# A change to a kernel

A Trainium2 kernel in Tile for eight cores. Each change is traced through the code before it is run; then its result is given, and at the end why.

## The inputs

From the reference program:

~~~python
D_MODEL = 1024
BATCH = 1
SEQ = 128
DEPTH = 2
DEC_BATCH = 1
DEC_SEQ = 512
PAST_LEN = 128
GRID_W = 64
A_HEAD = 64
A_WIDTH = D_MODEL
A_HEADS = A_WIDTH // A_HEAD
A_DECAY_RANK = 64
A_ICLR_RANK = 64
A_GATE_RANK = 128
A_COLS = 3 * A_WIDTH + 2 * A_DECAY_RANK + 2 * A_ICLR_RANK + A_GATE_RANK
POOL_WINDOWS = (2, 4, 8, 16)
B_GROUPS = len(POOL_WINDOWS)
B_WIDTH = D_MODEL // 2
B_GROUP = B_WIDTH // B_GROUPS
C_WIDTH = D_MODEL // 2
C_CONV = 31
IN_COLS = A_COLS + B_WIDTH + 2 * C_WIDTH + 3 * D_MODEL
P_HEADS = 8
P_KEYS = 128
P_EXPERTS = P_KEYS * P_KEYS
P_QDIM = 256
P_HALF = P_QDIM // 2
P_TOPK = 16
P_CHUNK = 128
EPS = 1e-6
GN_EPS = 64e-5
LN_EPS = 1e-5
kernel_name = 'hybrid_rwkv7_pool_conformer_peer_dit'
~~~

The reference program's inputs, by name, type and shape, before any split over the cores:

~~~text
x_prompt: bfloat16 [1, 128, 1024]
x_sample: bfloat16 [1, 512, 1024]
state_rwkv: bfloat16 [1, 2, 2, 16, 64, 64]
c: bfloat16 [1, 1024]
c_ctx: bfloat16 [1024]
ada_w: bfloat16 [2, 1024, 6144]
ada_b: bfloat16 [2, 6144]
norm1_g: bfloat16 [2, 1024]
norm2_g: bfloat16 [2, 1024]
w_in: bfloat16 [2, 1024, 8064]
shift_mu: bfloat16 [2, 3456]
decay_w0: bfloat16 [2, 2, 1024]
decay_w2: bfloat16 [2, 2, 64, 1024]
iclr_a0: bfloat16 [2, 2, 1024]
iclr_a2: bfloat16 [2, 2, 64, 1024]
gate_g2: bfloat16 [2, 128, 1024]
k_k: bfloat16 [2, 1024]
k_a: bfloat16 [2, 1024]
r_k: bfloat16 [2, 16, 64]
gn_g: bfloat16 [2, 1024]
gn_b: bfloat16 [2, 1024]
w_a_out: bfloat16 [2, 1024, 1024]
pool_w: bfloat16 [2, 4, 128, 128]
pool_b: bfloat16 [2, 4, 128]
pool_scale: bfloat16 [2, 512]
w_b_out: bfloat16 [2, 512, 1024]
conv_w: bfloat16 [2, 31, 512]
conv_b: bfloat16 [2, 512]
cln_g: bfloat16 [2, 512]
cln_b: bfloat16 [2, 512]
w_c_out: bfloat16 [2, 512, 1024]
w_out: bfloat16 [2, 1024, 1024]
peer_wq: bfloat16 [2, 1024, 2048]
peer_keys: bfloat16 [2, 8, 2, 128, 128]
peer_u: bfloat16 [2, 16384, 1024]
peer_v: bfloat16 [2, 16384, 1024]
final_g: bfloat16 [1024]
~~~

## The kernel

This version passes the check below. Parts that the changes do not touch are left out, as marked.

~~~python
import contextlib
import numpy as np
import ml_dtypes
import concourse.bass as bass
from concourse import mybir
from concourse.kernels.custom_comms.mesh import tile_mesh_allgather_device, tile_mesh_alltoall_device
A = mybir.ActivationFunctionType
ALU = mybir.AluOpType
F32 = mybir.dt.float32
BF = mybir.dt.bfloat16
U32 = mybir.dt.uint32
PSUM = bass.MemoryType.PSUM
GROUPS = [list(range(8))]
AX = ("core_a", "core_b", "hbm")
W = 642
PC = 514
CP0 = [0, 128, 256, 384, PC]
HALF_C = 0.5 * float(np.exp(-0.5))
L = 2
DBG = None
def input_shard_spec():
    return {
# ... lines 23 to 44 left out
def _tables():
    i = np.arange(64)
    fwd_s = (i[:, None] < i[None, :]).astype(np.float32)
    fwd_i = (i[:, None] <= i[None, :]).astype(np.float32)
    bwd_s, bwd_i = fwd_s.T.copy(), fwd_i.T.copy()
    t = {}
    for d, (s, inc) in enumerate([(fwd_s, fwd_i), (bwd_s, bwd_i)]):
        np_ = np.concatenate([s, inc], axis=1)
        np_ = np.concatenate([np_, np_], axis=0)
        t["mnp%d" % d] = np_
        l = np.concatenate([s.T, s.T], axis=0)
        t["ml%d" % d] = l
    for lv in range(6):
        b = 1 << lv
        m = ((i[:, None] // (2 * b) == i[None, :] // (2 * b)) & (i[:, None] % (2 * b) >= b) & (i[None, :] % (2 * b) < b)).astype(np.float32)
        for d, mm in ((0, m), (1, m.T)):
            mm = mm + np.eye(64, dtype=np.float32)
            t["mg%d%d" % (d, lv)] = np.concatenate([mm, mm], axis=0)
    p = np.arange(128)
    t["ident"] = np.eye(128, dtype=np.float32)
    t["ii"] = np.concatenate([np.eye(64), np.eye(64)], axis=0).astype(np.float32)
    t["bd"] = (p[:, None] // 64 == p[None, :] // 64).astype(np.float32)
    t["iota"] = np.tile(np.arange(128, dtype=np.float32)[None, :], (128, 1))
    out = {}
    off = 0
    cols = []
    for k, v in t.items():
        v = v.astype(np.float32)
        out[k] = (off, v.shape[1])
        off += v.shape[1]
        cols.append(v)
    return out, np.concatenate(cols, axis=1)
def _avg_tables():
    res = np.zeros((8, 128, 296), np.float32)
    for c in range(8):
        w = (2, 4, 8, 16)[c // 2]
        for ln in (8, 128):
            idx = np.arange(ln)
            lo = np.clip(idx - w // 2, 0, ln)
            hi = np.clip(idx - w // 2 + w, 0, ln)
            m = np.zeros((ln, ln), np.float32)
            for i in range(ln):
                m[lo[i]:hi[i], i] = 1.0
                m[i, i] -= hi[i] - lo[i]
            inv = 1.0 / (hi - lo).astype(np.float32)
            if ln == 8:
                for b in range(4):
                    res[c, :64, b * 8:b * 8 + 8] = m[2 * b]
                    res[c, 64:, b * 8:b * 8 + 8] = m[2 * b + 1]
                res[c, :, 32:40] = inv
            else:
                res[c, :, 40:168] = m
                res[c, :, 168:296] = inv
    return res
PEE = mybir.EngineType.PE
ACTE = mybir.EngineType.Activation
LNEXP = "natural_log_exp_and_others"
class K:
    pass
def kernel(tc, ins, outs):
    nc = tc.nc
    k = K()
    k.tc, k.nc, k.ins, k.outs = tc, nc, ins, outs
    with (
        tc.tile_pool(name="cst", bufs=1) as k.cst,
        tc.tile_pool(name="wts", bufs=1) as k.wts,
        tc.tile_pool(name="com", bufs=1) as k.com,
        tc.tile_pool(name="psA", bufs=2, space=PSUM) as k.psA,
        tc.tile_pool(name="psB", bufs=2, space=PSUM) as k.psB,
    ):
        _body(k)
def dbg(k, name, ap, shape):
    if DBG is None:
        return
    t = k.nc.dram_tensor("dbg_" + name, list(shape), ap.dtype)
    DBG.append("dbg_" + name)
    k.nc.sync.dma_start(out=t[tuple(slice(None) for _ in shape)], in_=ap)
def ps2(k, name):
    return k.psA.tile([128, 1024], F32, name=name, tag="psA")
def ps1(k, name, tag="psB"):
    return k.psB.tile([128, 512], F32, name=name, tag=tag)
def psb(k, name, tag="psB"):
    return k.psB.tile([128, 1024], BF, name=name, tag=tag)
def gate(k, dst, src):
    k.nc.gpsimd.tensor_copy(dst, src)
@contextlib.contextmanager
def phase(k, name):
    with k.tc.tile_pool(name=name + "1", bufs=1) as k.wk1, k.tc.tile_pool(name=name + "2", bufs=2) as k.wk2:
        yield
def _body(k):
    nc = k.nc
    k.pid = nc.sync.partition_id()
    with phase(k, "set"):
        _setup(k)
    for l in range(L):
        k.S = k.sc[l]
        h1 = _norm_mod(k, 0)
        hT = k.com.tile([128, 8, 8, 80], BF, name="hT")
        tile_mesh_allgather_device(k.tc, hT[:], h1[:], "R p k t -> S p R k t", replica_groups=GROUPS)
        if l == 0:
            _vec_dma(k)
        with phase(k, "mix%d" % l):
            h2 = _mix(k, l, hT)
        with phase(k, "peer%d" % l), k.tc.manual_schedule(engines={mybir.EngineType.PE}):
            _peer(k, l, h2)
    with phase(k, "fin"):
        _final(k)
def _setup(k):
    nc, ins = k.nc, k.ins
    offs, tab = _tables()
    ctab = nc.inline_tensor(tab.astype(ml_dtypes.bfloat16), name="ctab")
    atab = nc.inline_tensor(_avg_tables().astype(np.float32), name="atab")
    cb = k.cst.tile([128, tab.shape[1]], BF, name="cb")
    nc.scalar.dma_start(out=cb[:], in_=ctab[:, :])
    def c_b(nm):
        o, n = offs[nm]
        return cb[:, o:o + n]
    k.idf = k.cst.tile([128, 128], F32, name="idf")
    nc.vector.tensor_copy(k.idf[:], c_b("ident"))
    k.c_b = c_b
    k.avg = k.cst.tile([128, 296], F32, name="avg")
    nc.sync.dma_start(out=k.avg[:], in_=atab[bass.ds(k.pid, 1), :, :].rearrange("o p n -> p (o n)"))
    k.avm = k.cst.tile([128, 32, 64], BF, name="avm")
    nc.vector.tensor_tensor(out=k.avm[:], in0=c_b("ii").unsqueeze(1).to_broadcast([128, 32, 64]),
                            in1=k.avg[:, 0:32].unsqueeze(2).to_broadcast([128, 32, 64]), op=ALU.mult)
    k.avp = k.cst.tile([128, 128], BF, name="avp")
    nc.vector.tensor_copy(k.avp[:], k.avg[:, 40:168])
    k.ones_b = k.cst.tile([128, 128], BF, name="ones_b")
    nc.vector.memset(k.ones_b[:], 1.0 / 1024.0)
    k.ones_c = k.cst.tile([128, 128], F32, name="ones_c")
    nc.vector.memset(k.ones_c[:], 1.0 / 512.0)
    k.bdg = k.cst.tile([128, 128], BF, name="bdg")
    nc.vector.tensor_scalar(out=k.bdg[:], in0=c_b("bd"), scalar1=1.0 / 64.0, scalar2=None, op0=ALU.mult)
    k.cen = k.cst.tile([128, 128], BF, name="cen")
    nc.vector.tensor_tensor(out=k.cen[:], in0=c_b("ident"), in1=k.bdg[:], op=ALU.subtract)
    k.zero = k.cst.tile([128, 320], BF, name="zero")
    nc.vector.memset(k.zero[:], 0.0)
    k.smask = []
    for d in range(2):
        sm = k.cst.tile([128, W], BF, name="smask%d" % d)
        nc.vector.memset(sm[:], 1.0)
        e = 0 if d == 0 else 63
        nc.vector.memset(sm[:, e:e + 449:64], 0.0)
        nc.vector.memset(sm[:, PC + e:PC + e + 65:64], 0.0)
        nc.vector.memset(sm[:, 512:514], 0.0)
        k.smask.append(sm)
    bias = k.cst.tile([128, 8], F32, name="bias")
    for i, v in enumerate([1e-6, 64e-5, 1e-5, 15.0 * float(np.log(2.0))]):
        nc.vector.memset(bias[:, i:i + 1], v)
    k.eps, k.gneps, k.lneps, k.b15 = (bias[:, i:i + 1] for i in range(4))
    k.xT = k.cst.tile([128, 8, 80], F32, name="xT")
    xin = k.wk1.tile([80, 1024], BF, name="xin")
    nc.scalar.dma_start(out=xin[0:64, :], in_=ins["x_sample"][0, :, :])
    nc.scalar.dma_start(out=xin[64:80, :], in_=ins["x_prompt"][0, :, :])
    for g in range(2):
        pt = psb(k, "pt")
        for j in range(4):
            kt = 4 * g + j
            nc.tensor.transpose(pt[:, j * 80:(j + 1) * 80], xin[:, kt * 128:(kt + 1) * 128], c_b("ident")[0:80, 0:80])
        nc.vector.tensor_copy(k.xT[:, 4 * g:4 * g + 4, :], pt[:, 0:320].rearrange("p (k t) -> p k t", k=4))
    k.st_out = k.cst.tile([64, L, 2, 2, 64], BF, name="st_out")
    _cond(k)
    k.vec, k.sc = [None] * L, [None] * L
    _prep_layer(k, 0, k.wk1.tile([128, 8, 768], BF, name="aw"))
def _prep_layer(k, l, aw):
    ml = _mods(k, l, aw)
    k.sc[l] = _scales(k, l, ml)
    if l == 0:
        _load_win(k, 0)
def _cond(k):
    nc, ins = k.nc, k.ins
    ci = k.wk1.tile([68, 128], BF, name="ci")
# ... lines 217 to 222 left out
    pt = psb(k, "pt")
    nc.tensor.transpose(pt[:, 0:68], ci[:], k.c_b("ident")[0:68, 0:68])
    cT = k.cst.tile([128, 68], F32, name="cT")
    nc.vector.tensor_copy(cT[:], pt[:, 0:68])
    th = k.wk1.tile([128, 16], F32, name="cth")
    nc.scalar.activation(th[:], cT[:, 0:16], A.Tanh, scale=0.5)
    nc.vector.tensor_scalar(out=th[:], in0=th[:], scalar1=0.5, scalar2=0.5, op0=ALU.mult, op1=ALU.add)
    nc.vector.tensor_mul(th[:], th[:], cT[:, 0:16])
    hl = k.cst.tile([128, 8, 2, 2], BF, name="chl")
    thv = th[:].rearrange("p (n k) -> p k n", n=2)
    nc.vector.tensor_copy(hl[:, :, 0, :], thv)
    nc.vector.tensor_tensor(out=hl[:, :, 1, :], in0=thv, in1=hl[:, :, 0, :], op=ALU.subtract)
    k.abT, k.hl, k.cT = cT[:, 16:28], hl, cT
def _mods(k, l, aw):
    nc, ins = k.nc, k.ins
    nc.sync.dma_start(out=aw[:], in_=ins["ada_w"][l, :, :].rearrange("(k p) n -> p k n", p=128))
    pm = ps1(k, "pm")
    for j in range(6):
        for kt in range(8):
            nc.tensor.matmul(pm[:, j * 4:j * 4 + 4], aw[:, kt, j * 128:(j + 1) * 128], k.hl[:, kt, :, :], start=kt == 0, stop=kt == 7)
    sm = k.cst.tile([128, 6, 4], F32, name="msum")
    nc.vector.tensor_copy(sm[:], pm[:, 0:24].rearrange("p (j n) -> p j n", n=4))
    ms = k.cst.tile([128, 6, 2], F32, name="ms%d" % l)
    nc.vector.tensor_add(ms[:], sm[:, :, 0:2], sm[:, :, 2:4])
    nc.vector.tensor_add(ms[:], ms[:], k.abT[:, l * 6:l * 6 + 6].unsqueeze(2).to_broadcast([128, 6, 2]))
    k.ms0 = ms
    mr = k.cst.tile([128, 8, 6, 2], F32, name="mr%d" % l)
    tile_mesh_allgather_device(k.tc, mr[:], ms[:], "R p j n -> S p R j n", replica_groups=GROUPS)
    return mr
def _scales(k, l, mr):
    nc, v = k.nc, k.cT
    f = mr[:].rearrange("p r j n -> p (r j) n")
    S = [f[:, m * 8:(m + 1) * 8, :] for m in range(6)]
    for m, o in ((1, 28 + 8 * l), (4, 44 + 8 * l)):
        nc.vector.scalar_tensor_tensor(out=S[m], in0=S[m], scalar=1.0, in1=v[:, o:o + 8].unsqueeze(2).to_broadcast([128, 8, 2]),
                                       op0=ALU.add, op1=ALU.mult)
    return S
def _vec_dma(k):
    nc, ins, pid = k.nc, k.ins, k.pid
    rw = k.com.tile([96, 128], BF, name="rw")
# ... lines 263 to 283 left out
def _vec_fin(k):
    nc = k.nc
    pt = psb(k, "pt")
    nc.tensor.transpose(pt[:, 0:96], k.rw[:], k.c_b("ident")[0:96, 0:96])
    v = k.cst.tile([128, L, 124], F32, name="vec")
    for c0, p0, b, a in ((0, 0, 2, 3), (6, 12, 2, 2), (10, 20, 6, 1), (32, 32, 4, 4), (56, 64, 1, 15), (71, 94, 1, 1)):
        nc.vector.tensor_copy(v[:, :, c0:c0 + b * a].rearrange("p l (b a) -> p l b a", b=b),
                              pt[:, p0:p0 + 2 * a * b].rearrange("p (b l a) -> p l b a", b=b, l=2))
    ts = nc.vector.tensor_scalar
    ts(out=v[:, :, 96:102], in0=v[:, :, 0:6], scalar1=0.5, scalar2=None, op0=ALU.mult)
    ts(out=v[:, :, 0:6], in0=v[:, :, 0:6], scalar1=-1.0, scalar2=1.0, op0=ALU.mult, op1=ALU.add)
    ts(out=v[:, :, 6:10], in0=v[:, :, 6:10], scalar1=0.5, scalar2=None, op0=ALU.mult)
    ts(out=v[:, :, 102:103], in0=v[:, :, 11:12], scalar1=0.5, scalar2=None, op0=ALU.mult)
    ts(out=v[:, :, 103:104], in0=v[:, :, 11:12], scalar1=-0.5, scalar2=1.0, op0=ALU.mult, op1=ALU.add)
    nc.vector.tensor_mul(v[:, :, 104:108], v[:, :, 32:36], v[:, :, 36:40])
    ts(out=v[:, :, 108:124], in0=v[:, :, 56:72], scalar1=0.5, scalar2=None, op0=ALU.mult)
    k.vec = [v[:, l, :] for l in range(L)]
def _rstd(k, preload=True):
    nc = k.nc
    sq = k.com.tile([128, 8, 80], F32, name="nsq")
    sqb = k.com.tile([128, 8, 80], BF, name="sqb", tag="h")
    nc.scalar.activation(sqb[:], k.xT[:], A.Square)
    if preload:
        nc.scalar.preload_act_table_set(LNEXP)
    pn = ps1(k, "pn")
    for kt in range(8):
        nc.tensor.matmul(pn[:, 0:80], k.ones_b[:], sqb[:, kt, :], start=kt == 0, stop=kt == 7)
    r = k.com.tile([128, 80], F32, name="nr")
    nc.scalar.activation(r[:], pn[:, 0:80], A.Ln, bias=k.eps)
    nc.scalar.activation(r[:], r[:], A.Exp, scale=-0.5)
    nc.vector.tensor_mul(sq[:], k.xT[:], r[:].unsqueeze(1).to_broadcast([128, 8, 80]))
    return sq
GRP = ((0, 64), (64, 80))
def _mod_op(k, out, in0, m, op, lo=0, hi=80):
    for n, (a, b) in enumerate(GRP):
        a, b = max(a, lo), min(b, hi)
        if a < b:
            k.nc.vector.tensor_tensor(out=out[:, :, a - lo:b - lo], in0=in0[:, :, a - lo:b - lo],
                                      in1=k.S[m][:, :, n:n + 1].to_broadcast([128, 8, b - a]), op=op)
def _norm_mod(k, m0):
    with k.tc.manual_schedule(engines={ACTE}):
        xn = _rstd(k, m0 == 0)
    _mod_op(k, xn, xn, m0 + 1, ALU.mult)
    h = k.com.tile([128, 8, 80], BF, name="h")
    _mod_op(k, h, xn, m0, ALU.add)
    return h
def _load_win(k, l, after=None):
    nc, ins, pid = k.nc, k.ins, k.pid
    win = k.wts.tile([128, 8, 1664], BF, name="win", tag="win")
    if after is not None:
        gate(k, win[0:1, 0, 0:1664:64], after)
    wi = ins["w_in"]
    def ld(dst, c0, n, dyn=0):
        src = wi[l, :, bass.ds(pid * dyn + c0, n)] if dyn else wi[l, :, c0:c0 + n]
        nc.sync.dma_start(out=win[:, :, dst:dst + n], in_=src.rearrange("(k p) n -> p k n", p=128))
    for i in range(3):
        ld(384 + 16 * i, 3072 + 128 * i, 16, 16)
    for i in (1, 0, 2):
        if l == 0 and i == 0:
            gate(k, win[0:1, 0, 0:128:16], k.ms0[0:1, 0:4, :].rearrange("p a b -> p (a b)"))
            gate(k, win[0:1, 0, 256:384:16], k.ms0[0:1, 0:4, :].rearrange("p a b -> p (a b)"))
        ld(i * 128, i * 1024, 128, 128)
    k.win = win
    if l:
        _load_win_b(k, l)
def _load_win_b(k, l, h1=None):
    nc, ins, pid, win = k.nc, k.ins, k.pid, k.win
    wi = ins["w_in"]
    if h1 is not None:
        gate(k, win[0:1, 0, 768:1664:64], h1[0:1, 7, 66:80])
    def ld(dst, c0, n, dyn):
        nc.sync.dma_start(out=win[:, :, dst:dst + n], in_=wi[l, :, bass.ds(pid * dyn + c0, n)].rearrange("(k p) n -> p k n", p=128))
# ... lines 356 to 360 left out
    w2 = k.com.tile([128, 2, 128], BF, name="w2l")
    nc.sync.dma_start(out=w2[:, 0, :], in_=ins["decay_w2"][l, :, :, :].rearrange("d r n -> (d r) n"))
    nc.sync.dma_start(out=w2[:, 1, :], in_=ins["iclr_a2"][l, :, :, :].rearrange("d r n -> (d r) n"))
    g2 = k.com.tile([128, 128], BF, name="g2l")
    nc.sync.dma_start(out=g2[:], in_=ins["gate_g2"][l, :, :])
    st = k.com.tile([128, 2, 64], BF, name="stl")
    nc.sync.dma_start(out=st[:], in_=ins["state_rwkv"][0, l, :, :, :, :].rearrange("d h v k -> (h v) d k"))
    k.w2, k.g2, k.stl = w2, g2, st
def _load_late(k, l, lor):
    nc, ins = k.nc, k.ins
    pw = k.com.tile([128, 8, 128], BF, name="poolw")
    nc.sync.dma_start(out=pw[64:128, :, :], in_=ins["pool_w"][l, :, :, :].rearrange("g (a p) n -> p (g a) n", p=64))
    k.pw = pw
    late = k.wts.tile([128, 26624], BF, name="late", tag="late")
    k.wa = late[:, 0:8192].rearrange("p (r n) -> p r n", r=8)
# ... lines 376 to 384 left out
    wq = k.com.tile([128, 8, 256], BF, name="wqs")
    nc.sync.dma_start(out=wq[:], in_=ins["peer_wq"][l, :, :].rearrange("(k p) n -> p k n", p=128))
    kr = k.com.tile([128, 2, 128], BF, name="kraw")
    nc.sync.dma_start(out=kr[:], in_=ins["peer_keys"][l, 0, :, :, :].rearrange("a n q -> n a q"))
    k.wq, k.kr = wq, kr
def _ut(k, l, j):
    nc, ins = k.nc, k.ins
    ur = k.wk2.tile([128, 1024], BF, name="ur", bufs=3)
    nc.sync.dma_start(out=ur[:], in_=ins["peer_u"][l, j * 128:(j + 1) * 128, :])
    pt = psb(k, "ptu", "psC")
    for kt in range(8):
        nc.tensor.transpose(pt[:, kt * 128:(kt + 1) * 128], ur[:, kt * 128:(kt + 1) * 128], k.c_b("ident"))
    ut = k.wk2.tile([128, 8, 128], BF, name="ut", bufs=3)
    nc.scalar.copy(ut[:], pt[:].rearrange("p (k e) -> p k e", k=8))
    return ut
NU = 13
def _ut_early(k, l, js):
    nc = k.nc
    for j in js:
        if j >= NU:
            break
        ur = k.wk1.tile([128, 1024], BF, name="ure%d" % j, tag=("d_npm", "d_mqm", "d_Rh", "d_ar")[j % 4])
        nc.sync.dma_start(out=ur[:], in_=k.ins["peer_u"][l, j * 128:(j + 1) * 128, :])
        k.urs[j] = ur
def _ut_turn(k, l, js):
    nc = k.nc
    for j in js:
        pt = psb(k, "ptu", "psC")
        for kt in range(8):
            nc.tensor.transpose(pt[:, kt * 128:(kt + 1) * 128], k.urs[j][:, kt * 128:(kt + 1) * 128], k.c_b("ident"))
        nc.scalar.copy(k.utp[:, j], pt[:].rearrange("p (k e) -> p k e", k=8))
        _ut_early(k, l, (j + 4,))
def _proj(k, hT, c0, name, n=128):
    nc = k.nc
    pp = ps2(k, name)
    for kt in range(8):
        nc.tensor.matmul(pp[0:n, 0:512], k.win[:, kt, c0:c0 + n], hT[:, :, kt, 0:64], start=kt == 0, stop=kt == 7)
    for kt in range(8):
        nc.tensor.matmul(pp[0:n, 512:640], k.win[:, kt, c0:c0 + n], hT[:, :, kt, 64:80], start=kt == 0, stop=kt == 7)
    return pp
def sp(ap):
    return ((ap[:, 0:512], 0, 512), (ap[:, 512:640], PC, 128))
def _lo(k, hT):
    nc = k.nc
    ls = k.wk1.tile([48, 8, 80], BF, name="los", tag="sgu")
    lr = k.wk1.tile([128, 3, 640], BF, name="lor", tag="d_X")
    pp = ps2(k, "plo")
    for a, b, o, w in ((0, 64, 0, 512), (64, 80, 512, 128)):
        for kt in range(8):
            nc.tensor.matmul(pp[0:48, o:o + w], k.win[:, kt, 384:432], hT[:, :, kt, a:b], start=kt == 0, stop=kt == 7)
        nc.scalar.copy(ls[:, :, a:b], pp[0:48, o:o + w].rearrange("p (s t) -> p s t", s=8))
    tile_mesh_allgather_device(k.tc, lr[:], ls[:].rearrange("p s t -> p (s t)"), "R (i p) f -> S (R p) i f", sizes=dict(p=16), replica_groups=GROUPS)
    k.ls = ls
    return lr
def _mix(k, l, hT):
    nc = k.nc
    if l == 0:
        aw = k.wts.tile([128, 8, 768], BF, name="aw1", tag="late")
# ... lines 443 to 445 left out
    TW = lambda nm, dt=BF: wk1.tile([128, W], dt, name=nm)
    def shifted(i, nm):
        pad = wk2.tile([128, W + 2], BF, name="pad")
# ... lines 449 to 451 left out
        if i < 3:
            pp = _proj(k, hT, i * 128, "pp")
            nc.scalar.copy(pad[:, 1:513], pp[:, 0:512])
            nc.scalar.copy(pad[:, 515:643], pp[:, 512:640])
        else:
            src = lor[:, i - 3, :].rearrange("p (s t) -> p s t", s=8)
            nc.gpsimd.tensor_copy(pad[:, 1:513].rearrange("p (s t) -> p s t", s=8), src[:, :, 0:64])
            nc.gpsimd.tensor_copy(pad[:, 515:643].rearrange("p (s t) -> p s t", s=8), src[:, :, 64:80])
        t1 = wk1.tile([128, W], BF, name="sh1", tag="E0")
        tt(out=t1[:], in0=pad[:, 0:W], in1=pad[:, 2:W + 2], op=ALU.add)
        t2 = wk1.tile([128, W], BF, name="sh2", tag="E1")
# ... lines 463 to 465 left out
        return xa
    with k.tc.manual_schedule(engines={mybir.EngineType.PE}):
        lor = _lo(k, hT)
        if l == 0:
# ... lines 470 to 482 left out
    sq = wk1.tile([128, W], BF, name="tmpb")
    tt(out=sq[:], in0=kkr[:], in1=kkr[:], op=ALU.mult)
    pk = ps2(k, "pk")
    ssq = wk1.tile([128, W], F32, name="tmpf")
    for a, o, n in sp(pk):
        nc.tensor.matmul(a, k.c_b("bd"), sq[:, o:o + n], start=True, stop=True)
        ts(out=ssq[:, o:o + n], in0=a, scalar1=1e-24, scalar2=None, op0=ALU.max)
        act(ssq[:, o:o + n], ssq[:, o:o + n], A.Ln, scale=float(2.0 ** 30))
# ... lines 491 to 498 left out
    vtok = wk1.tile([128, 5, 128], BF, name="vtok")
    pt = psb(k, "pt")
    for cp in range(5):
        nc.tensor.transpose(pt[:, cp * 128:(cp + 1) * 128], vx[:, CP0[cp]:CP0[cp] + 128], k.c_b("ident"))
    nc.scalar.copy(vtok[:], pt[:, 0:640].rearrange("p (c n) -> p c n", c=5))
    glo = shifted(5, "glo")
# ... lines 505 to 508 left out
    for a, o, n in sp(pg):
        nc.tensor.matmul(a, k.g2[:], glo[:, o:o + n], start=True, stop=True)
        nc.scalar.copy(gx[:, o:o + n], a)
    kds = TW("kds")
    yacc = wk1.tile([128, 640], F32, name="yacc")
    yb16 = wk1.tile([128, 640], BF, name="yb16", tag="kkr")
    def prep(d, B):
        ds = slice(d * 64, (d + 1) * 64)
        pz = ps2(k, "pz")
        lt = wk1.tile([128, W], F32, name="tmpf")
        nc.vector.memset(lt[:, 512:514], 0.0)
        for a, o, n in sp(pz):
            nc.tensor.matmul(a, k.w2[ds, 0, :], wlo[ds, o:o + n], start=True, stop=True)
            act(lt[:, o:o + n], a, A.Tanh, scale=0.5, bias=v[:, 6 + d:7 + d])
        ts(out=lt[:], in0=lt[:], scalar1=1.0, scalar2=None, op0=ALU.add)
        F = wk1.tile([128, W], F32, name="Fc")
        if d == 0:
            nc.vector.tensor_tensor_scan(F[:], k.smask[0][:], lt[:], 0.0, ALU.mult, ALU.add)
        else:
            nc.vector.tensor_tensor_scan(F[:, ::-1], k.smask[1][:, ::-1], lt[:, ::-1], 0.0, ALU.mult, ALU.add)
        tt(out=lt[:], in0=F[:], in1=lt[:], op=ALU.subtract)
# ... lines 530 to 535 left out
        wc = wk1.tile([128, 10], F32, name="wcol%d" % d)
        e = 63 if d == 0 else 0
        act(wc[:, 0:8], F[:, e:e + 449:64], A.Exp, scale=-HALF_C)
        act(wc[:, 8:10], F[:, PC + e:PC + e + 65:64], A.Exp, scale=-HALF_C)
        pa = ps2(k, "pa")
        at = wk1.tile([128, W], BF, name="tmpb")
        nc.vector.memset(at[:, 512:514], 0.0)
        for a, o, n in sp(pa):
            nc.tensor.matmul(a, k.w2[ds, 1, :], alo[ds, o:o + n], start=True, stop=True)
            act(at[:, o:o + n], a, A.Tanh, scale=0.5, bias=v[:, 8 + d:9 + d])
        kd = TW("kd")
        ts(out=kd[:], in0=at[:], scalar1=v[:, 102:103], scalar2=v[:, 103:104], op0=ALU.mult, op1=ALU.add)
        tt(out=kd[:], in0=kd[:], in1=kx[:], op=ALU.mult)
        if d == 0:
            nc.gpsimd.tensor_copy(kds[:], kd[:])
        else:
            tt(out=kds[:], in0=kds[:], in1=kd[:], op=ALU.add)
        ts(out=at[:], in0=at[:], scalar1=0.5, scalar2=0.5, op0=ALU.mult, op1=ALU.add)
# ... lines 554 to 571 left out
    def bonus():
        pr = wk1.tile([128, W], BF, name="E0")
        ts(out=pr[:], in0=rx[:], scalar1=v[:, 12:13], scalar2=None, op0=ALU.mult)
        tt(out=pr[:], in0=pr[:], in1=kds[:], op=ALU.mult)
        bv = wk1.tile([128, 640], BF, name="bvv", tag="E1")
        for o, y, n in ((0, 0, 512), (PC, 512, 128)):
            pb = ps1(k, "pbn", "psC")
            nc.tensor.matmul(pb[:, 0:n], k.c_b("bd"), pr[:, o:o + n], start=True, stop=True)
            tt(out=bv[:, y:y + n], in0=vx[:, o:o + n], in1=pb[:, 0:n], op=ALU.mult)
        return bv
    bv = bonus()
    gxg = wk1.tile([128, 640], BF, name="gxg", tag="kd")
    bg = wk1.tile([128, 640], BF, name="bgb", tag="E2")
# ... lines 585 to 588 left out
    def gn():
        y = yb16
        dm = k.com.tile([128, 2], F32, name="dum")
# ... lines 592 to 594 left out
        ysq = wk1.tile([128, 640], BF, name="y_q", tag="d_btok")
        for o, n in ((0, 512), (512, 128)):
            nc.tensor.matmul(pm[:, o:o + n], k.cen[:], y[:, o:o + n], start=True, stop=True)
            act(ysq[:, o:o + n], pm[:, o:o + n], A.Square)
        pv = ps2(k, "pvr")
        rs = wk1.tile([128, 640], BF, name="rsb", tag="d_ktok")
        lnv = wk1.tile([128, 640], F32, name="lnv", tag="tmpf")
        for o, n in ((0, 512), (512, 128)):
            nc.tensor.matmul(pv[:, o:o + n], k.bdg[:], ysq[:, o:o + n], start=True, stop=True)
            act(lnv[:, o:o + n], pv[:, o:o + n], A.Ln, bias=k.gneps)
            act(rs[:, o:o + n], lnv[:, o:o + n], A.Exp, scale=-0.5)
        tt(out=rs[:], in0=rs[:], in1=gxg[:], op=ALU.mult)
        yn = wk1.tile([128, 640], BF, name="y_n", tag="alo")
        tt(out=yn[:], in0=pm[:, 0:640], in1=rs[:], op=ALU.mult)
        ya = wk1.tile([128, 8, 80], BF, name="ya", tag="kk")
        for o, n, s0, s1 in ((0, 512, 0, 64), (512, 128, 64, 80)):
            tt(out=ya[:, :, s0:s1], in0=yn[:, o:o + n].rearrange("p (s t) -> p s t", s=8),
               in1=bg[:, o:o + n].rearrange("p (s t) -> p s t", s=8), op=ALU.add)
        return ya
    with k.tc.manual_schedule(engines={ACTE, PEE}):
        ya = gn()
    k.utp = k.wts.tile([128, NU, 8, 128], BF, name="utp", tag="win")
    k.urs = {}
    yr = wk1.tile([128, 8, 80], BF, name="yr", tag="wlo")
    tile_mesh_alltoall_device(k.tc, yr[:], ya[:], replica_groups=GROUPS)
    with k.tc.manual_schedule(engines={PEE}):
        _ut_early(k, l, range(4))
        _ut_turn(k, l, range(4))
        _merge(k, l, yr)
        h2 = _norm_mod(k, 3)
        _ut_turn(k, l, range(7, NU))
    return h2
def v5(ps):
    return ps[:].rearrange("p (b n) -> p b n", b=2)[:, :, 0:320].rearrange("p b (c t) -> p b c t", c=5)
def _dir_tiles(k, d):
    spec = dict(be=[W], ka=[W], ar=[2, W], npm=[5, 2, 2, 64], mqm=[5, 2, 2, 64], X=[5, 2, 2, 64], Rh=[5, 2, 2, 64],
                btok=[5, 128], ktok=[5, 128], Ln=[5, 2, 64], c1=[5, 2, 64], rr=[5, 2, 64], s_s=[11, 64], s_p=[3, 64], z0=[1280])
    spec2 = dict(T0=[5, 2, 64], T1=[5, 2, 64], Tt0=[5, 2, 64], Tt1=[5, 2, 64], At=[5, 2, 64], NI=[5, 2, 64])
    B = {}
    def view(ap, sh):
        if len(sh) == 1:
            return ap
        names = "abcd"[:len(sh)]
        return ap.rearrange("p (%s) -> p %s" % (" ".join(names), " ".join(names)), **dict(zip(names, sh)))
    if d == 0:
        for n, sh in list(spec.items()) + list(spec2.items()):
            B[n] = view(k.wk1.tile([128, int(np.prod(sh))], BF, name="d_" + n)[:], sh)
    else:
        r1 = k.wts.tile([128, 13312], BF, name="r1", tag="win")
        r2 = k.com.tile([128, 5120], BF, name="r2", tag="hT")
        for reg, sp_, lim in ((r1, spec, 13312), (r2, spec2, 5120)):
            o = 0
            for n, sh in sp_.items():
                sz = int(np.prod(sh))
                if o + sz > lim:
                    B[n] = view(k.wk1.tile([128, sz], BF, name="e_" + n)[:], sh)
# ... lines 651 to 655 left out
def _rwkv_dir(k, l, d, ar, be, ka, vtok, wc, yacc, B, yb16):
    nc = k.nc
    wk1, wk2 = k.wk1, k.wk2
    tt, stt = nc.vector.tensor_tensor, nc.vector.scalar_tensor_tensor
    mm = lambda o, a, b, start=True, stop=True: nc.tensor.matmul(o, a, b, start=start, stop=stop)
    H = lambda i: slice(i * 64, (i + 1) * 64)
    he = [(h, e) for h in range(2) for e in range(2)]
    ident = k.c_b("ident")
    npm = B["npm"]
    mqm = B["mqm"]
    for dst, src in ((npm, be), (mqm, ka)):
        for c0, cn in ((0, 4), (4, 1)):
# ... lines 668 to 673 left out
            if dst is mqm:
                nc.scalar.copy(dst[:, c0:c0 + cn].rearrange("p c h a t -> p h c (a t)"), ps[:].rearrange("p (h c n) -> p h c n", h=2, c=4)[:, :, 0:cn, :])
                nc.gpsimd.tensor_tensor(out=dst[:, c0:c0 + cn].rearrange("p c h a t -> p (c h) (a t)"), in0=dst[:, c0:c0 + cn].rearrange("p c h a t -> p (c h) (a t)"),
                                        in1=k.c_b("mnp%d" % d).unsqueeze(1).to_broadcast([128, 2 * cn, 128]), op=ALU.mult)
                continue
            tt(out=dst[:, c0:c0 + cn].rearrange("p c h a t -> p h c (a t)"),
               in0=ps[:].rearrange("p (h c n) -> p h c n", h=2, c=4)[:, :, 0:cn, :],
               in1=k.c_b("mnp%d" % d).unsqueeze(1).unsqueeze(1).to_broadcast([128, 2, cn, 128]), op=ALU.mult)
    yield 1
    Ln = B["Ln"]
    ps = ps2(k, "pnl")
    for cp in range(5):
        for h, e in he:
            o = CP0[cp] + e * 64
            mm(ps[H(e), h * 512 + cp * 64:h * 512 + cp * 64 + 64], ar[H(h), 0, o:o + 64], be[H(h), o:o + 64])
    tt(out=Ln.rearrange("p c h t -> p h c t"), in0=v5(ps), in1=k.c_b("ml%d" % d).unsqueeze(1).unsqueeze(1).to_broadcast([128, 2, 5, 64]), op=ALU.mult)
    yield 1
    X = B["X"]
# ... lines 692 to 694 left out
    for i in range(3):
        pt = psb(k, "pt")
        for cp in range(5):
            o = CP0[cp]
            src = (ar[:, 0, o:o + 128], be[:, o:o + 128], ka[:, o:o + 128])[i]
            nc.tensor.transpose(pt[:, cp * 128:(cp + 1) * 128], src, ident)
        if i == 0:
            nc.scalar.copy(Rh[:, :, :, 0, :], pt[:, 0:640].rearrange("p (c h n) -> p c h n", c=5, h=2))
        else:
            nc.scalar.copy((btok if i == 1 else ktok), pt[:, 0:640].rearrange("p (c n) -> p c n", c=5))
    yield 1
    pmv = ps2(k, "pmv")
# ... lines 707 to 710 left out
    nc.scalar.copy(Rh[:, 4, :, 1, :], pmv[:, 512:640].rearrange("p (h n) -> p h n", h=2))
    ml = lambda dd, lv: k.c_b("mg%d%d" % (dd, lv)).unsqueeze(1).to_broadcast([128, 10, 64])
    f10 = lambda t: t.rearrange("p c h n -> p (c h) n")
    iib = k.c_b("ii").unsqueeze(1).to_broadcast([128, 10, 64])
    T, Tt, At, NI = B["T0"], B["Tt0"], B["At"], B["NI"]
    tt(out=f10(NI), in0=npm[:, :, :, 0, :].rearrange("p c h n -> p (c h) n"), in1=iib, op=ALU.add)
# ... lines 717 to 720 left out
    def prod(lhs, rhs, nm):
        ps = ps2(k, nm)
        for cp in range(5):
            for h, e in he:
                mm(ps[H(e), cp * 128 + h * 64:cp * 128 + h * 64 + 64], lhs[H(e), cp, h, :], rhs[H(e), cp, h, :])
        return ps[:, 0:640].rearrange("p (c n) -> p c n", c=10)
    for lv in range(1, 6):
# ... lines 728 to 733 left out
        if lv < 5:
            ps = prod(Tt, At, "pT")
            T = B["T%d" % (lv % 2)]
# ... lines 737 to 749 left out
    for e in range(2):
        mm(pc[:, e * 512:e * 512 + 320], ident, k.c_b("ii").unsqueeze(1).to_broadcast([128, 5, 64]), start=True, stop=False)
    for cp in range(5):
        for h, e in he:
# ... lines 754 to 758 left out
    for e in range(2):
        mm(pz[:, e * 512:e * 512 + 320], k.zero[:, 0:128], k.zero[:, 0:320], start=True, stop=False)
    for cp in range(5):
        for h, e in he:
# ... lines 763 to 765 left out
    tt(out=z0.rearrange("p (c e) n -> p e c n", e=2), in0=v5(pz),
       in1=wc[:].rearrange("p (c e) -> p e c", e=2).unsqueeze(3).to_broadcast([128, 2, 5, 64]), op=ALU.mult)
    order_s = list(range(8)) if d == 0 else list(range(7, -1, -1))
    order_p = [8, 9] if d == 0 else [9, 8]
    sin = {}
    s0 = psb(k, "pt")
    for h in range(2):
        nc.tensor.transpose(s0[H(h), 0:64], k.stl[H(h), d, :], ident[H(h), H(h)])
    s_s = B["s_s"]
    s_p = B["s_p"]
# ... lines 776 to 779 left out
    for chain, order, i in steps:
        c = order[i]
        sin[c] = chain[:, i, :]
        if chain is s_s and i == 7:
            continue
        ps = ps1(k, "pst")
        for h in range(2):
            mm(ps[H(h), 0:64], c1[H(h), c // 2, c % 2, :], chain[H(h), i, :])
# ... lines 788 to 792 left out
    for e in range(2):
        mm(prr[:, e * 512:e * 512 + 256], ident, ar[:, 1, 0:512].rearrange("p (c e t) -> p c e t", c=4, e=2)[:, :, e, :], start=True, stop=False)
        mm(prr[:, e * 512 + 256:e * 512 + 320], ident, ar[:, 1, PC + e * 64:PC + e * 64 + 64], start=False, stop=False)
    for cp in range(5):
        for h, e in he:
# ... lines 798 to 800 left out
    py = ps2(k, "py")
    for cp in range(5):
        for h, e in he:
            oc = slice(e * 512 + cp * 64, e * 512 + cp * 64 + 64)
            mm(py[H(h), oc], vtok[H(e), cp, h * 64:h * 64 + 64], mqm[H(e), cp, h, 1, :], start=True, stop=False)
            mm(py[H(h), oc], X[H(e), cp, h, 1, :], npm[H(e), cp, h, 1, :], start=False, stop=True)
    yv = yacc[:].rearrange("p (c e t) -> p e c t", c=5, e=2)
    if d == 0:
        nc.scalar.copy(yv, v5(py))
    else:
        tt(out=yv, in0=yv, in1=v5(py), op=ALU.add)
    yield 1
    fin = k.psA.tile([128, 2048], BF, name="pf", tag="psA")
    for h in range(2):
        nc.tensor.transpose(fin[0:64, h * 1024:h * 1024 + 64], s_p[H(h), 2, :], ident[H(h), H(h)])
    nc.scalar.copy(k.st_out[:, l, d, :, :], fin[0:64, :].rearrange("p (h n) -> p h n", h=2)[:, :, 0:64])
    yield 1
    pys = ps2(k, "pys")
    for c in order_p + order_s:
        for h in range(2):
            mm(pys[H(h), c * 64:c * 64 + 64], sin[c][H(h), :], rr[H(h), c // 2, c % 2, :])
    tt(out=yacc[:] if d == 0 else yb16[:], in0=yacc[:], in1=pys[:, 0:640], op=ALU.add)
def _proj2(k, hT, c0, n=128):
    nc = k.nc
    out = []
    for a, b, o, w in ((0, 64, 0, 512), (64, 80, 512, 128)):
        pp = ps1(k, "pj", "psC")
        for kt in range(8):
            nc.tensor.matmul(pp[0:n, 0:w], k.win[:, kt, c0:c0 + n], hT[:, :, kt, a:b], start=kt == 0, stop=kt == 7)
        out.append(pp[0:n, 0:w].rearrange("p (s t) -> p s t", s=8))
    return out
def _pc_proj(k, l, hT):
# ... lines 833 to 836 left out
    z = wk1.tile([128, 5, 64], BF, name="ztok")
    hp = wk1.tile([128, 8, 8, 16], BF, name="hprm", tag="dg")
    nc.gpsimd.tensor_copy(hp[:].rearrange("p k r t -> p r k t"), hT[:, :, :, 64:80])
    gs = wk1.tile([128, 8, 4, 80], BF, name="gsnd")
    us = wk1.tile([128, 8, 96], BF, name="us")
    up = wk1.tile([128, 160], BF, name="up")
# ... lines 843 to 845 left out
    sg = wk1.tile([128, 640], BF, name="sgu")
# ... lines 847 to 865 left out
def _pc_rest(k, l, pcs):
# ... lines 867 to 880 left out
    dg = wk1.tile([128, 16, 64], BF, name="dg")
# ... lines 882 to 890 left out
    gr = wk1.tile([128, 8, 4, 80], BF, name="grcv")
# ... lines 892 to 894 left out
def _bc_branch(k, l):
# ... lines 896 to 899 left out
    py = ps1(k, "pyb", "psC")
    yb = wk1.tile([128, 4, 80], BF, name="ybT")
# ... lines 902 to 906 left out
    uc = wk1.tile([128, 4, 80], F32, name="ucv", tag="E2")
# ... lines 908 to 912 left out
    mu = wk1.tile([128, 80], F32, name="lnm")
    nc.vector.tensor_copy(mu[:], pm[:, 0:80])
    tt(out=uc[:], in0=uc[:], in1=mu[:].unsqueeze(1).to_broadcast([128, 4, 80]), op=ALU.subtract)
    usq = wk1.tile([128, 4, 80], F32, name="usq", tag="kd")
# ... lines 917 to 921 left out
    act(mu[:], mu[:], A.Exp, scale=-0.5)
    tt(out=uc[:], in0=uc[:], in1=mu[:].unsqueeze(1).to_broadcast([128, 4, 80]), op=ALU.mult)
    tt(out=uc[:], in0=uc[:], in1=v[:, 40:44].unsqueeze(2).to_broadcast([128, 4, 80]), op=ALU.mult)
    tt(out=uc[:], in0=uc[:], in1=v[:, 44:48].unsqueeze(2).to_broadcast([128, 4, 80]), op=ALU.add)
    act(usq[:], uc[:], A.Tanh, scale=0.5)
    ts(out=usq[:], in0=usq[:], scalar1=0.5, scalar2=0.5, op0=ALU.mult, op1=ALU.add)
    yc = wk1.tile([128, 4, 80], BF, name="ycT", tag="sgu")
    tt(out=yc[:], in0=usq[:], in1=uc[:], op=ALU.mult)
    mg = wk1.tile([128, 8, 80], F32, name="mrg")
    def branch(w, n, src, dst, g):
        for b in range(2):
            pb = ps1(k, "pbo", "psC")
            for c in range(4):
                cc = 4 * b + c
                for r in range(n):
                    nc.tensor.matmul(pb[:, c * 80:(c + 1) * 80], w[:, r, cc * 128:(cc + 1) * 128], src[:, r, :], start=r == 0, stop=r == n - 1)
            tt(out=dst[:, 4 * b:4 * b + 4, :], in0=pb[:, 0:320].rearrange("p (c t) -> p c t", c=4), in1=gr[:, 4 * b:4 * b + 4, g, :], op=ALU.mult)
    branch(k.wb, 4, yb, mg, 1)
    m2 = wk1.tile([128, 8, 80], F32, name="mrg2", tag="Fc")
# ... lines 941 to 943 left out
def _v48(t):
    return t[:].rearrange("p (b c) t -> p b c t", b=2)
def _p48(ps):
    return ps[:].rearrange("p (b n) -> p b n", b=2)[:, :, 0:320].rearrange("p b (c t) -> p b c t", c=4)
def _g48(gr, g):
    return gr[:, :, g, :].rearrange("p (b c) t -> p b c t", b=2)
def _merge(k, l, yr):
    nc = k.nc
    wk1, gr, mg = k.wk1, k.gr, k.mg
    tt = nc.vector.tensor_tensor
    pa = ps2(k, "pao")
    for c in range(8):
        o = (c // 4) * 512 + (c % 4) * 80
        for r in range(8):
            nc.tensor.matmul(pa[:, o:o + 80], k.wa[:, r, c * 128:(c + 1) * 128], yr[:, r, :], start=r == 0, stop=r == 7)
    m2 = wk1.tile([128, 8, 80], F32, name="mrg2", tag="Fc")
    tt(out=_v48(m2), in0=_p48(pa), in1=_g48(gr, 0), op=ALU.mult)
    mb = wk1.tile([128, 8, 80], BF, name="mrgb")
    tt(out=mb[:], in0=mg[:], in1=m2[:], op=ALU.add)
    _ut_turn(k, l, range(4, 7))
    po = ps2(k, "poo")
    for c in range(8):
        o = (c // 4) * 512 + (c % 4) * 80
        for r in range(8):
            nc.tensor.matmul(po[:, o:o + 80], k.wo[:, r, c * 128:(c + 1) * 128], mb[:, r, :], start=r == 0, stop=r == 7)
    m3 = wk1.tile([128, 8, 80], F32, name="mrg2", tag="Fc")
    for n, (a, b) in enumerate(GRP):
        tt(out=_v48(m3)[:, :, :, a:b], in0=_p48(po)[:, :, :, a:b],
           in1=k.S[2][:, :, n:n + 1].rearrange("p (b c) o -> p b c o", b=2).to_broadcast([128, 2, 4, b - a]), op=ALU.mult)
    tt(out=k.xT[:], in0=k.xT[:], in1=m3[:], op=ALU.add)
def _peer(k, l, h2):
    nc, ins = k.nc, k.ins
    wk1, wk2 = k.wk1, k.wk2
    tt, ts, stt = nc.vector.tensor_tensor, nc.vector.tensor_scalar, nc.vector.scalar_tensor_tensor
    act = nc.scalar.activation
    ident = k.c_b("ident")
    hT = k.com.tile([128, 8, 8, 80], BF, name="hT")
    tile_mesh_allgather_device(k.tc, hT[:], h2[:], "R p k t -> S p R k t", replica_groups=GROUPS)
    lt = k.wts.tile([128, 26624], BF, name="vvh", tag="late")
# ... lines 983 to 988 left out
    def ublock(j, mid=None):
        for jj in range(NU, 16):
            if j + 6 >= jj and jj not in uts:
                uts[jj] = _ut(k, l, jj)
        ut = uts[j]
        pu = ps2(k, "pu")
        for q in range(2):
            if q and mid is not None:
                mid()
            for kt in range(8):
                nc.tensor.matmul(pu[:, q * 512:q * 512 + 320], ut[:, kt, :], hT[:, 4 * q:4 * q + 4, kt, :], start=kt == 0, stop=kt == 7)
        act(hid[:, j].rearrange("p (q r) t -> p q (r t)", q=2), pu[:].rearrange("p (q n) -> p q n", q=2)[:, :, 0:320], A.Gelu)
    scr = wk1.tile([128, 5120], F32, name="scr", tag="Gr")
# ... lines 1002 to 1007 left out
    t3 = wk1.tile([48, 8, 80], F32, name="t3")
    ptk = psb(k, "ptk", "psC")
    for a in range(2):
        nc.tensor.transpose(ptk[:, a * 128:(a + 1) * 128], k.kr[:, a, :], ident)
    nc.scalar.copy(kT, ptk[:, 0:256].rearrange("p (a n) -> p a n", a=2))
    for a in range(2):
# ... lines 1014 to 1019 left out
    top = wk1.tile([128, 2, 5, 16], F32, name="top")
    i1 = wk1.tile([128, 5, 16], U32, name="i1u")
    for i in range(5):
        pss = ps1(k, "pss")
        for a in range(2):
            nc.tensor.matmul(pss[:, a * 128:(a + 1) * 128], qT[:, a, i, :, :].rearrange("p r t -> p (r t)"), kT[:, a, :], start=True, stop=True)
        nc.scalar.copy(s[:, i, :, :], pss[:, 0:256].rearrange("p (a n) -> p a n", a=2))
        for a in (1, 0):
            t = top[:, a, i, :]
            sv = s[:, i, a, :]
            s2 = wk2.tile([128, 128], F32, name="srep")
# ... lines 1031 to 1036 left out
    nc.gpsimd.tensor_copy(pk[:, :, 0:128], s[:, :, 1, :])
    tt(out=e2, in0=s[:, :, 1, :], in1=top[:, 1, :, 0:1].to_broadcast([128, 5, 128]), op=ALU.subtract)
    act(pk[:, :, 128:192].bitcast(BF), e2, A.Exp)
    pd = nc.dram_tensor("packd%d" % l, [8, 5, 16, 192], F32)
    tile_mesh_alltoall_device(k.tc, pd[:, :, :, :].rearrange("h i p w -> h p i w"), pk, "R (S p) i w -> S R p i w", sizes=dict(p=16), replica_groups=GROUPS)
    co = 0
    for a0, an, n in ((0, 1, 16), (1, 1, 8), (2, 1, 5), (3, 1, 4), (4, 1, 3), (5, 3, 2), (8, 8, 1)):
        for a in range(a0, a0 + an) if n > 1 else (None,):
            if a is None:
                tt(out=cand[:, :, co:co + 8], in0=top[:, 0, :, 8:16], in1=top[:, 1, :, 0:1].to_broadcast([128, 5, 8]), op=ALU.add)
                co += 8
            else:
                tt(out=cand[:, :, co:co + n], in0=top[:, 1, :, 0:n], in1=top[:, 0, :, a:a + 1].to_broadcast([128, 5, n]), op=ALU.add)
                co += n
    best = wk1.tile([128, 5, 16], F32, name="best")
    for i in range(5):
        c2 = wk2.tile([128, 50], F32, name="crep", bufs=1)
# ... lines 1054 to 1056 left out
    gz = wk1.tile([128, 5, 16], F32, name="gz")
    tt(out=gz[:], in0=best[:], in1=best[:, :, 0:1].to_broadcast([128, 5, 16]), op=ALU.subtract)
    act(gz[:], gz[:], A.Exp)
    zz = wk1.tile([128, 5], F32, name="zsum")
    nc.vector.tensor_reduce(zz[:], gz[:], mybir.AxisListType.X, ALU.add)
    nc.vector.reciprocal(zz[:], zz[:])
    tr3 = wk1.tile([128, 5, 3, 16], F32, name="tr3")
    nc.vector.tensor_copy(tr3[:, :, 0, :], i1[:])
    f = tr3[:, :, 1, :]
    tt(out=f, in0=top[:, 0], in1=top[:, 0, :, 0:1].to_broadcast([128, 5, 16]), op=ALU.subtract)
    act(f, f, A.Exp)
    tt(out=f, in0=f, in1=zz[:].unsqueeze(2).to_broadcast([128, 5, 16]), op=ALU.mult)
    b15 = best[:, :, 15:16].to_broadcast([128, 5, 16])
    tt(out=tr3[:, :, 2, :], in0=b15, in1=top[:, 0], op=ALU.subtract)
    thr = wk1.tile([128, 5, 16], F32, name="thrn")
# ... lines 1072 to 1082 left out
    q3 = wk1.tile([128, 3, 80], F32, name="q3")
    tile_mesh_alltoall_device(k.tc, q3[:], t3[:], "R (x a) S t -> S (R a) x t", sizes=dict(a=16), replica_groups=GROUPS)
    Gh = [k.wk1.tile([128, 8, 16, 40], BF, name="G%d" % b) for b in range(2)]
    Grt = wk1.tile([128, 2, 8, 16, 40], BF, name="Gr", tag="Gr")
    ublock(6)
    ublock(7)
    def chunk(c, mid=None):
        rep = wk2.tile([128, 8, 192], F32, name="rep", bufs=3)
        if c < 3:
            gate(k, rep[0:1, 0, 0:8], t3[0:1, 0, 0:8])
        nc.sync.dma_start(out=rep[:], in_=pd[:, c // 2, (c % 2) * 8:(c % 2) * 8 + 8, :].rearrange("h p w -> h (p w)").unsqueeze(1).to_broadcast([8, 16, 1536]))
        for b in range(2):
            pg = ps1(k, "pg4")
            for j in range(4):
                tl = b * 4 + j
                t = c * 8 + tl
                ct = wk2.tile([128, 128], BF, name="ct", bufs=10)
                stt(out=ct[:], in0=rep[:, tl, 0:128], scalar=q3[:, 2, t:t + 1], in1=rep[:, tl, 128:192].bitcast(BF), op0=ALU.is_ge, op1=ALU.mult)
                at = wk2.tile([128, 128], BF, name="atk", bufs=12)
                eng = nc.gpsimd if j == 3 or (j == 1 and b == 1 and c < 7) else nc.vector
                eng.tensor_scalar(out=at[:], in0=k.c_b("iota"), scalar1=q3[:, 0, t:t + 1], scalar2=q3[:, 1, t:t + 1], op0=ALU.is_equal, op1=ALU.mult)
                nc.tensor.matmul(pg[:, j * 128:(j + 1) * 128], ct[:], at[:], start=True, stop=True)
            t0 = (c * 8 + b * 4) % 40
            nc.scalar.copy(Gh[c // 5][:, :, :, t0:t0 + 4].rearrange("p s i t -> p t (s i)"), pg[:].rearrange("p (t i) -> p t i", t=4))
            if b == 0:
                yield
        if c % 5 == 4:
            b = c // 5
            tile_mesh_alltoall_device(k.tc, Grt[:, b].rearrange("p r i t -> p r (i t)"), Gh[b][:].rearrange("p r i t -> p r (i t)"), replica_groups=GROUPS)
    vos = [wk1.tile([128, 8, 8, 40], BF, name="vo%d" % b, tag="G%d" % b) for b in range(2)]
    hvs = [hid[:, :, :, b * 40:(b + 1) * 40] for b in range(2)]
    def gmul(b):
        for j in range(0, 16, 4):
            tt(out=hvs[b][:, j:j + 4], in0=hvs[b][:, j:j + 4], in1=Grt[:, b].rearrange("p r j t -> p j r t")[:, j:j + 4], op=ALU.mult)
    def vgroup(b, c):
        pv = ps2(k, "pv")
        for q in range(2):
            for j in range(16):
                nc.tensor.matmul(pv[:, q * 512:q * 512 + 320], vv[:, j, (c + q) * 128:(c + q + 1) * 128], hvs[b][:, j], start=j == 0, stop=j == 15)
        src = pv[:].rearrange("p (q n) -> p q n", q=2)[:, :, 0:320].rearrange("p q (r t) -> p q r t", r=8)
        dst = vos[b][:, :, c:c + 2, :].rearrange("p r q t -> p q r t")
        if c % 4 or b == 0:
            nc.scalar.copy(dst, src)
        else:
            nc.vector.tensor_copy(dst, src)
    vrs = []
    def vsend(b):
        vr = Grt[:, b, :, 0:8, :]
        tile_mesh_alltoall_device(k.tc, vr.rearrange("p r c t -> p r (c t)"), vos[b][:].rearrange("p r c t -> p r (c t)"), replica_groups=GROUPS)
        vrs.append(vr)
    for c in range(8):
        g = chunk(c)
        next(g)
        ublock(8 + c, lambda: next(g, None))
    if l + 1 < L:
        _load_win(k, l + 1, after=Grt[0:1, 0, 0, 0, 0:26])
    gmul(0)
    vgroup(0, 0)
    for c in (8, 9):
        for _ in chunk(c):
            pass
    for c in (2, 4, 6):
        vgroup(0, c)
    vsend(0)
    gmul(1)
    for c in (0, 2, 4, 6):
        vgroup(1, c)
    vsend(1)
    for b, vr in enumerate(vrs):
        pr = ps1(k, "prd")
        for r in range(8):
            nc.tensor.matmul(pr[:, 0:320], ident, vr[:, r], start=r == 0, stop=r == 7)
        m3 = wk1.tile([128, 8, 40], F32, name="mrg3")
        _mod_op(k, m3, pr[:, 0:320].rearrange("p (c t) -> p c t", c=8), 5, ALU.mult, b * 40, b * 40 + 40)
        tt(out=k.xT[:, :, b * 40:(b + 1) * 40], in0=k.xT[:, :, b * 40:(b + 1) * 40], in1=m3[:], op=ALU.add)
def _final(k):
    nc = k.nc
    wk1 = k.wk1
    xn = _rstd(k)
    xb = k.com.tile([128, 8, 80], BF, name="h")
    nc.vector.tensor_tensor(out=xb[:], in0=xn[:], in1=k.cT[:, 60:68].unsqueeze(2).to_broadcast([128, 8, 80]), op=ALU.mult)
    pt = psb(k, "pt")
    for kt in range(8):
        nc.tensor.transpose(pt[0:80, kt * 128:(kt + 1) * 128], xb[:, kt, :], k.c_b("ident"))
    xo = k.wk1.tile([80, 1024], BF, name="xin")
    nc.vector.tensor_copy(xo[:], pt[0:80, :])
    sr = wk1.tile([64, 8, 512], BF, name="srcv")
    tile_mesh_allgather_device(k.tc, sr[:], k.st_out[:].rearrange("p l d h n -> p (l d h n)"), "R p f -> S p R f", replica_groups=GROUPS)
    for l in range(L):
        for d in range(2):
            for h in range(2):
                o = (l * 2 + d) * 128 + h * 64
                nc.sync.dma_start(out=k.outs[2][0, l, d, h:16:2, :, :].rearrange("r v n -> v r n"), in_=sr[:, :, o:o + 64])
    xg = wk1.tile([80, 8, 1024], BF, name="xg")
    tile_mesh_allgather_device(k.tc, xg[:], xo[:], "R p f -> S p R f", replica_groups=GROUPS)
    nc.sync.dma_start(out=k.outs[1][0, :, :].rearrange("(r p) d -> p r d", r=8), in_=xg[0:64, :, :])
    nc.scalar.dma_start(out=k.outs[0][0, :, :].rearrange("(r p) d -> p r d", r=8), in_=xg[64:80, :, :])
~~~

## The check

Each version is built for the chip and then run in the instruction-level simulator with its race detector on. The run must end, and the outputs must be finite and agree with the reference within bounds. A version can fail by a data race, a semaphore race, a deadlock, NaN or inf, wrong values, a read of memory that it has not written, or a refusal by the build. The simulator fills memory that was never written with NaN and refuses most reads of bytes that still belong to an earlier tile. Tile gives a tile its slot at its first write; tiles of one tag take their slots in the order in which the code first writes them, while other ready work may be reordered; a deadlock over slots is found when the kernel is built.

## Change 1, to the kernel above

~~~diff
--- before.py
+++ after.py
@@ -1134,9 +1134,8 @@
         g = chunk(c)
         next(g)
         ublock(8 + c, lambda: next(g, None))
-    if l + 1 < L:
-        _load_win(k, l + 1, after=Grt[0:1, 0, 0, 0, 0:26])
-    gmul(0)
+        if c == 6:
+            gmul(0)
     vgroup(0, 0)
     for c in (8, 9):
         for _ in chunk(c):
@@ -1144,6 +1143,8 @@
     for c in (2, 4, 6):
         vgroup(0, c)
     vsend(0)
+    if l + 1 < L:
+        _load_win(k, l + 1, after=Grt[0:1, 1, 0, 0, 0:26])
     gmul(1)
     for c in (0, 2, 4, 6):
         vgroup(1, c)
~~~

### Trace

1. The diff, hunk by hunk.
 - Hunk 1a removes `_load_win(k, l + 1, after=Grt[0:1, 0, 0, 0, 0:26])` after the chunk loop. It touches tag "win", the tiles `w2l`, `g2l` and `stl` that `_load_win_b` loads, the sync DMA queue and one gpsimd gate.
 - Hunk 1b removes `gmul(0)` after the loop and adds it inside, under `if c == 6`, behind `ublock(8 + c, ...)`. It touches `hid[:, 0:16, :, 0:40]` and `Grt[:, 0]` on VectorE.
 - Hunk 2 adds `_load_win(k, l + 1, after=Grt[0:1, 1, 0, 0, 0:26])` between `vsend(0)` and `gmul(1)`.

2. Which blocks exist at the new call? `ublock(j)` ends with `act(hid[:, j]..., A.Gelu)`. Printed calls are `ublock(6)`, `ublock(7)`, then `ublock(8 + c, ...)` for c = 0..7. Trip c = 0 writes `hid[:, 8]`, trip c = 3 writes `hid[:, 11]`, trip c = 6 writes `hid[:, 14]`, and trip c = 7 writes `hid[:, 15]`. At the added line the last traced block is 14.

3. What does `gmul(0)` read? It loops `for j in range(0, 16, 4)` with `tt(out=hvs[b][:, j:j + 4], in0=hvs[b][:, j:j + 4], in1=Grt[:, b]...[:, j:j + 4], op=ALU.mult)`. The trips cover blocks 0-3, 4-7, 8-11 and 12-15. The last reads `hid[:, 15, :, 0:40]`, whose writer `ublock(15)` comes one trip later in program order.

4. Could reordering repair this? Dependencies are recorded in code order, so the multiply at j = 12 is traced before the Gelu of block 15. The Gelu writing `hid[:, 15]` becomes a write after a read and is held behind the multiply. No schedule puts block 15's Gelu first.

5. Who owns those bytes before? The definition of `hid` is in lines 983 to 988, left out. The sizes are suggestive: `lt` is `[128, 26624]` with tag "late"; `vv` at 16 blocks x 1024 is 16384, and `hid` at 16 x 8 x 80 is 10240, and together they are 26624. If `hid` is that part, its slot earlier held the layer's `late` tile with `wa`, `wb` and `wo`, so the unwritten block 15 still holds another tile's data. If it is a separate tile, the bytes are simply not written by it. In either case no printed line fills block 15 first. The first meeting is in layer 0.

6. What follows if the read were let through? The multiply stores a product over `hid[:, 15, :, 0:40]`, then `ublock(15)` overwrites all of block 15 with bare Gelu values. `vgroup(0, c)` would then sum block 15 without its factor from `Grt[:, 0]`, for tokens 0..39 of every rank. That is a wrong value on every schedule, but it comes after the read.

7. Is `Grt[:, 0]` ready at c = 6? `if c % 5 == 4` fires at c = 4 with b = 0. The generator for c = 4 is advanced by `next(g)` and again by `mid()` inside `ublock(12)`, which runs it to its end, including `tile_mesh_alltoall_device` into `Grt[:, 0]`. That write is traced two trips before the new reader. Closed.

8. Is the new gate operand legal? `Grt` is `[128, 2, 8, 16, 40]`, so `[0:1, 1, 0, 0, 0:26]` is 26 elements of 40, matching `win[0:1, 0, 0:1664:64]`, 26 elements. Both are SBUF operands, on gpsimd. The bytes come from the exchange at c = 9, traced before `vgroup(0, 2)` and so before the gate. `gmul(1)` only reads `Grt[:, 1]`, and `vsend(1)`, which overwrites part of it, is traced after the gate.

9. Can the later "win" load form a slot cycle? The slot's holder is `utp`, NU = 13 blocks, last read by `ublock(12)` at c = 4. Nothing between the old and new place of the load reads `k.win`; the next reader is layer 1's projection. The gate waits on the c = 9 exchange, which needs no part of the new `win`. No cycle appears in the printed lines.

10. Weighing. The moved load and the exchange order hold. The certain fault is the j = 12 multiply of `gmul(0)`, reading `hid[:, 15]` before `ublock(15)` writes it. It is met before the missing factor could reach an output, so the forecast is a refused read of unwritten or foreign bytes, with wrong values behind it should the hidden lines have filled that block.

Verdict before the run: it reads memory that it has not written, or goes out of bounds (chance of passing: 2 in 100).

### Result

The version read memory that it had not written, or went out of bounds.

~~~text
concourse.bass_interp.WorkerFailure: Worker process crashed during simulation: 1 (exit code 1), 2 (exit code 1), 3 (exit code 1), 4 (exit code 1), 5 (exit code 1), 6 (exit code 1), 7 (exit code 1), 8 (exit code 1)
Worker 1 raised RuntimeError: Attempt to read data for sbuf tensor vvh_2761 (id: 172) accessed memory that's partially uninitialized
(The other workers' errors are in this exception's `raised`, and on stderr.)
~~~

## Trying a fix

Step 3 found this fault: the j = 12 multiply of `gmul(0)` precedes `ublock(15)`. Worker 1's `vvh_2761` (id 172) is `lt`, which likely holds `hid`, as step 5 supposed; "partially uninitialized" fits block 15 alone being unwritten. That quarter must wait until after the loop.

~~~diff
--- before.py
+++ after.py
@@ -1112,6 +1112,6 @@
     vos = [wk1.tile([128, 8, 8, 40], BF, name="vo%d" % b, tag="G%d" % b) for b in range(2)]
     hvs = [hid[:, :, :, b * 40:(b + 1) * 40] for b in range(2)]
-    def gmul(b):
-        for j in range(0, 16, 4):
+    def gmul(b, js=range(0, 16, 4)):
+        for j in js:
             tt(out=hvs[b][:, j:j + 4], in0=hvs[b][:, j:j + 4], in1=Grt[:, b].rearrange("p r j t -> p j r t")[:, j:j + 4], op=ALU.mult)
     def vgroup(b, c):
@@ -1136,5 +1136,6 @@
         ublock(8 + c, lambda: next(g, None))
         if c == 6:
-            gmul(0)
+            gmul(0, range(0, 12, 4))
+    gmul(0, (12,))
     vgroup(0, 0)
     for c in (8, 9):
~~~

At c = 6 the multiplies now cover blocks 0 to 11, all traced by then; blocks 12 to 15 follow `ublock(15)` and precede `vgroup(0, 0)`. Each block is still multiplied once, and no tile is added. The remaining risk is the moved `_load_win`, whose gate the first run never reached: it reads `Grt[:, 1]` after the c = 9 exchange and before `vsend(1)`, and a slot cycle through the load would already have stopped the first version's build. A pass is likely. Chance of passing: 90 in 100.

The patched version passed the check.

The pass confirms that the split cures the fault. The moved `_load_win` passed only together with it, and the patched version was not run on a chip. The patch gives up the early place for one quarter of `gmul(0)`. The cause's "must wait until after the loop" is too strong: `ublock(8 + c, ...)` writes block 15 at c = 7, so a place behind it in that trip would also do. The definition of `hid` is left out, but the message names `vvh`, and the patch moves only a multiply that reads `hid` and `Grt[:, 0]`; so `hid` lies in `lt`, and only its columns there stay a guess.

## Why change 1 failed

The rule: a read traced before its writer gets no dependency on that writer; the later write is held behind the read instead. Before the change the whole `gmul(0)` stood after the chunk loop, so all sixteen blocks of `hid` had been written in program order (the writes of blocks 0 to 5 are in left-out lines). A chip would be harmed too, by the code, through the lost `Grt[:, 0]` factor that step 6 describes (not run).

The trace in hindsight. Steps 2 and 3 decided it, and step 4 rightly excluded a rescue by reordering. Recounted: 16384 + 10240 = 26624; 1664 / 64 = 26 gate elements, the last at column 1600; the exchange for b = 0 is at c = 4, two trips before c = 6. Step 5 guessed from left-out lines where `hid` lies. The message supports that guess, but it speaks of uninitialized memory in that tile rather than of another tile's data, so the words "still holds another tile's data" in step 5 are not borne out. Step 9 assumed that `ublock` takes `utp` for blocks below 13, which also rests on left-out lines. The patched version keeps `_load_win` and its gate where the change put them, so its pass agrees with what steps 8 and 9 expected of that move.

To carry over. When a consumer is moved to an earlier place, check that every index it reads has been written before that place in program order. In a loop that produces the blocks in ascending order, as here, it is enough to compare the highest index read with the highest index written by then.
